# A change to a kernel

A Trainium2 kernel in Tile. Each change is traced through the code before it is run; then its result is given, and at the end why.

## The inputs

From the reference program:

~~~python
D_MODEL = 1024
BATCH = 1
SEQ = 1024
DEPTH = 1
DEC_BATCH = 8
DEC_SEQ = 8
PAST_LEN = 4096
PAGE_SIZE = 128
N_HEADS = 8
N_KV_HEADS = 2
HEAD_DIM = 64
GQA_GROUP = N_HEADS // N_KV_HEADS
IDX_HEADS = 8
IDX_DIM = 64
TOPK_MAX = 256
Q_BLOCK = 128
GLA_HEADS = 4
GLA_DK_TOT = D_MODEL // 2
GLA_DV_TOT = D_MODEL
GLA_DK = GLA_DK_TOT // GLA_HEADS
GLA_DV = GLA_DV_TOT // GLA_HEADS
GATE_RANK = 16
GATE_TAU = 16.0
GLA_CHUNK = 64
D_FF = 4 * D_MODEL
NORM_EPS = 1e-5
DN_ALPHA = (2 * DEPTH) ** 0.25
DN_BETA = (8 * DEPTH) ** -0.25
PROJ_SPLITS = (
    ('q_a', N_HEADS * HEAD_DIM),
    ('k_a', N_KV_HEADS * HEAD_DIM),
    ('v_a', N_KV_HEADS * HEAD_DIM),
    ('q_i', IDX_HEADS * IDX_DIM),
    ('k_i', IDX_DIM),
    ('w_i', IDX_HEADS),
    ('q_b', GLA_DK_TOT),
    ('k_b', GLA_DK_TOT),
    ('v_b', GLA_DV_TOT),
    ('g_b', GLA_DV_TOT),
    ('a_b', GATE_RANK),
    ('gate_a', D_MODEL),
    ('gate_b', D_MODEL),
)
kernel_name = 'dsa_gla_gated_hybrid_step'
def setup_inputs(seed: int = 0) -> dict:
    key = jax.random.key(seed)
    ks = jax.random.split(key, 24)
    f32 = jnp.float32
    n_pages = PAST_LEN // PAGE_SIZE
    used = DEC_BATCH * n_pages
    n_pool = used + max(1, used // 4)
    def nrm(k, shape, scale):
        return jax.random.normal(k, shape, f32) * scale
    page_table = jax.random.permutation(ks[0], n_pool)[:used].reshape(DEC_BATCH, n_pages).astype(jnp.int32)
    return {
        'x_prompt': nrm(ks[1], (BATCH, SEQ, D_MODEL), 1.0),
        'x_sample': nrm(ks[2], (DEC_BATCH, DEC_SEQ, D_MODEL), 1.0),
        'cache_k': nrm(ks[3], (DEPTH, n_pool, PAGE_SIZE, N_KV_HEADS, HEAD_DIM), 1.0),
        'cache_v': nrm(ks[4], (DEPTH, n_pool, PAGE_SIZE, N_KV_HEADS, HEAD_DIM), 1.0),
        'cache_kidx': nrm(ks[5], (DEPTH, n_pool, PAGE_SIZE, IDX_DIM), 1.0),
        'state_gla': nrm(ks[6], (DEPTH, DEC_BATCH, GLA_HEADS, GLA_DK, GLA_DV), 0.5),
        'page_table': page_table,
        'w_in': nrm(ks[7], (DEPTH, D_MODEL, D_IN), D_MODEL ** -0.5),
        'w_alpha2': nrm(ks[8], (DEPTH, GATE_RANK, GLA_DK_TOT), GATE_RANK ** -0.5),
        'b_alpha': nrm(ks[9], (DEPTH, GLA_DK_TOT), 0.1),
        'gla_norm_g': 1.0 + nrm(ks[10], (DEPTH, GLA_DV), 0.02),
        'w_attn_o': nrm(ks[11], (DEPTH, N_HEADS * HEAD_DIM, D_MODEL), (N_HEADS * HEAD_DIM) ** -0.5),
        'w_gla_o': nrm(ks[12], (DEPTH, GLA_DV_TOT, D_MODEL), GLA_DV_TOT ** -0.5),
        'w_out': nrm(ks[13], (DEPTH, D_MODEL, D_MODEL), DN_BETA * D_MODEL ** -0.5),
        'ln1_g': 1.0 + nrm(ks[14], (DEPTH, D_MODEL), 0.02),
        'ln1_b': nrm(ks[15], (DEPTH, D_MODEL), 0.02),
        'w_ff1': nrm(ks[16], (DEPTH, D_MODEL, D_FF), D_MODEL ** -0.5),
        'w_ff2': nrm(ks[17], (DEPTH, D_FF, D_MODEL), DN_BETA * D_FF ** -0.5),
        'ln2_g': 1.0 + nrm(ks[18], (DEPTH, D_MODEL), 0.02),
        'ln2_b': nrm(ks[19], (DEPTH, D_MODEL), 0.02),
    }
def setup_inputs(seed=0):
    import zlib
    import numpy as np
    out = dict(_drawn_inputs(seed))
    spreads = {}
    factors = {'gla_norm_g': 25.03,
     'ln1_g': 2.757,
     'ln1_b': 2.762,
     'ln2_g': 8.436,
     'ln2_b': 8.232,
     'cache_k': 3.815,
     'cache_v': 2.992,
     'cache_kidx': 3.147}
    for name, (base, spread) in spreads.items():
        noise = np.random.default_rng([zlib.crc32(name.encode()), seed]).standard_normal(out[name].shape)
        drawn = base * np.exp(spread * noise) if base else spread * noise
        out[name] = __import__('jax').numpy.asarray(drawn.astype(out[name].dtype))
    for name, factor in factors.items():
        out[name] = (out[name] * factor).astype(out[name].dtype)
    return out
~~~

## The kernel

This version passes the check below. Parts that the changes do not touch are left out, as marked.

~~~python
from collections import deque
from contextlib import ExitStack
import numpy as np
import concourse.bacc as bacc
import concourse.bass as bass
import concourse.tile as tile
from concourse import bass_utils, mybir
from concourse._compat import with_exitstack
from concourse.masks import make_identity
F32 = mybir.dt.float32
F32R = mybir.dt.float32r
BF = mybir.dt.bfloat16
# ... lines 13 to 18 left out
DRAM = bass.MemoryType.DRAM
P = 128
TP = 1024
TS = 64
T = TP + TS
KT = 8
NB = 8
PAST = 4096
KEYS = PAST + TS
HALF = 2048
SW = HALF + TS
NPOOL = 320
# ... lines 31 to 37 stand in the diff
ALPHA = 2.0 ** 0.25
# ... lines 39 to 49 stand in the diff
KAHEAD = 2
NGA = 2
# ... lines 52 to 58 stand in the diff
NAHL = 4
OBLATE = -9.0
GAHEAD = 2
BLEAD = 1
# ... lines 63 to 81 left out
def f32(ap):
    return ap.bitcast(F32)
def view(ap, offset, dims):
    return bass.AP(tensor=ap.tensor, offset=ap.offset + offset, ap=[list(d) for d in dims])
class Counted(Exception):
    pass
class Clock:
# ... lines 89 to 96 left out
        self.after = {}
# ... lines 98 to 102 left out
    def take(self, tile, name, tag, bufs):
        k = (name, self.seen.get((name, None), 0))
        self.seen[name, None] = k[1] + 1
        n = tile.tensor.name
        self.key[n] = k
        self.seen[k] = 0
        if self.uses:
            free = self.free.setdefault(tag, [0.0] * bufs)
            self.left[n] = (self.uses.get(k, 0), tag)
            if free:
                t = min(free)
                free.remove(t)
            else:
                t = self.t["pe"] + 3.0
                self.owed[tag] = self.owed.get(tag, 0) + 1
                self.short.append((tag, name))
            self.after[n] = t
        return tile
# ... lines 121 to 136 left out
    def span(ap):
# ... lines 138 to 141 left out
        lo = ap.offset % max(d[0][0], 1)
        return name, lo, lo + 1 + sum((c - 1) * abs(s) for s, c in list(d)[1:])
    def ready(self, ap):
        name, lo, hi = self.span(ap)
        return max((t for a, b, t in self.written.get(name, ()) if a < hi and b > lo), default=0.0)
    def bank(self, tile):
        name = tile.tensor.name
        self.psum.add(name)
        free = [i for i in range(8) if self.banks[i] is None or self.banks[i] not in self.pinned]
        i = min(free, key=lambda i: self.used.get(self.banks[i], 0.0))
        self.after[name] = self.used.get(self.banks[i], 0.0)
        self.banks[i] = name
# ... lines 154 to 161 left out
            return 0.069 + n * {"reciprocal": 0.00625, "tensor_tensor_scan": 0.0021}.get(op, 0.00104) + 0.06 * (aps > 3)
# ... lines 163 to 180 left out
    def note(self, e, op, a, k):
# ... lines 182 to 193 left out
        held = e in self.shared and self.locks(e, op, outs, ins)
# ... lines 195 to 217 left out
        for x in outs:
            name, lo, hi = self.span(x)
# ... lines 220 to 225 left out
        self.clock, self.raw, self.name = clock, raw, name
# ... lines 227 to 234 left out
    def __init__(self, clock, gen, engines=("dve", "act"), slack=2.0, margin=None):
        self.clock, self.gen, self.engines, self.slack = clock, gen, engines, slack
# ... lines 237 to 254 left out
class Order:
    def __init__(self, clock):
        self.clock = clock
        self.streams = []
    def add(self, gen, engines=("dve", "act"), slack=2.0, margin=None, at=None):
        s = Stream(self.clock, gen, engines, slack, margin)
        self.streams.insert(len(self.streams) if at is None else at, s)
# ... lines 262 to 264 left out
        while not all(s.done for s in list(until)):
# ... lines 266 to 283 left out
def hybrid_step(ctx, tc, A, O, uses):
    nc = tc.nc
    clock = Clock(uses)
    eng = [Engine(clock, r, n) for r, n in ((nc.tensor, "pe"), (nc.vector, "dve"), (nc.scalar, "act"), (nc.gpsimd, "pool"), (nc.sync, "sp"))]
    pe, dve, act, pool, sp = eng
    psum = ctx.enter_context(tc.tile_pool(name="psum", bufs=8, space=PSUM))
    dram = ctx.enter_context(tc.tile_pool(name="dram", bufs=1, space=DRAM))
    consts = ctx.enter_context(tc.tile_pool(name="consts", bufs=1))
    both = ctx.enter_context(tc.tile_pool(name="both", bufs=1))
    ctx.enter_context(tc.manual_schedule())
    qa_s = dram.tile([8, P, T], F32R, name="qa_s")
# ... lines 295 to 301 stand in the diff
        t = psum.tile([P, 512], F32, name=name, tag="bank", bufs=8)
        clock.bank(t)
        if pin:
            clock.pinned.add(t.tensor.name)
        return t
    def unpin(t):
# ... lines 308 to 314 stand in the diff
    lnp = const("lnp", [P, 4, 8])
    env = locals()
    with ExitStack() as ph:
        front(ph, tc, env, A, O)
    with ExitStack() as ph:
        back(ph, tc, env, A, O)
# ... lines 321 to 324 left out
def front(ph, tc, env, A, O):
    nc = tc.nc
    clock = env["clock"]
    pe, dve, act, pool, sp = env["eng"]
    bank, unpin, const, idf = env["bank"], env["unpin"], env["const"], env["idf"]
    qa_s, ka_s, va_s, ob_s, at_s, ga_s = (env[n] for n in ("qa_s", "ka_s", "va_s", "ob_s", "at_s", "ga_s"))
    pgs = ph.enter_context(tc.tile_pool(name="pgs", bufs=1))
    env["deep"] = 1 << 30
    env["alone"] = ()
    gpool = ph.enter_context(tc.tile_pool(name="csg", bufs=1))
    phase = ph.enter_context(ExitStack())
    cs = [phase.enter_context(tc.tile_pool(name="csa", bufs=1, reuse_waits="tile"))]
    order = Order(clock)
    def page(name, dt=F32, shape=None):
        return clock.take(pgs.tile(shape or [P, T], dt, name=name, tag="pg", bufs=NPG), name, "pg", NPG)
    def small(name, n=512, dt=F32, p=P):
        if n * (1 if dt == I8 else 4) <= 1024:
            return clock.take(pgs.tile([p, n], dt, name=name, tag="sh", bufs=NSH), name, "sh", NSH)
        return clock.take(pgs.tile([p, n], dt, name=name, tag="sm", bufs=NSM), name, "sm", NSM)
    def tiny(name, n=8, dt=F32, p=P):
        return clock.take(pgs.tile([p, n], dt, name=name, tag="ty", bufs=24), name, "ty", 24)
    def cst(name, shape, dt=F32):
        return clock.take(cs[0].tile(shape, dt, name=name, tag=name, bufs=1), name, "cst " + name, 1)
    def csg(name, shape, dt=F32):
        return clock.take(gpool.tile(shape, dt, name=name, tag=name, bufs=1), name, "csg " + name, 1)
    def sub(out, a, b, late=0.0):
        n = out.free_size() if callable(out.free_size) else out.free_size
        if clock.t["pool"] + 0.0021 * n < clock.t["dve"] + 0.00104 * n + late:
            pool.tensor_tensor(out, a, b, op=OP.subtract)
        else:
            dve.tensor_sub(out, a, b)
# ... lines 356 to 362 left out
    sp.dma_start(ptab, view(A["page_table"], 0, [[0, P], [32, 8], [1, 32]]))
    ptg = cst("ptg", [P, 2], I32)
    sp.dma_start(ptg, A["page_rows"])
    jobs = []
    wt = {}
    def w_load(i):
        src, kt, m = jobs[i][0]
        pages = []
        for k0 in range(0, kt, 1024 // m):
            kn = min(1024 // m, kt - k0)
            r = page(f"wr{i}_{k0}", F32, [P, kn, m])
            sp.dma_start(r, src[:, k0:k0 + kn, :])
            pages.append([r, None, kn])
        wt[i] = pages
    def w_split(i):
        for n, e in enumerate(wt[i]):
            r = e[0]
            h = page(f"wh{i}_{n}", F32R, list(r.shape))
            l = page(f"wl{i}_{n}", F32R, list(r.shape))
            act.activation(h, r, AF.Copy)
            sub(l, r, f32(h), WLATE if 1 < state["job"] < mix_at - 1 else 0.0)
            e[0], e[1] = h, l
    state = {"dma": 0, "split": 0, "job": 0}
# ... lines 386 to 406 left out
    for c, (c0, n) in enumerate(CH):
# ... lines 408 to 429 left out
    ci_s = [env["dram"].tile([P, 8192], F32, name=f"ci_s{i}") for i in range(2)]
# ... lines 431 to 452 left out
    for c, (c0, n) in enumerate(CH):
# ... lines 454 to 461 left out
    def iota_f(name, shape, pattern, base=0):
# ... lines 463 to 489 left out
    for _ in range(NGA):
# ... lines 491 to 529 left out
        c0, n = CH[c]
        ps = bank(name, True)
# ... lines 532 to 539 left out
        c0, n = CH[c]
# ... lines 541 to 589 left out
    def idx_prompt():
        yield lambda: s_wtok.done
        for grp in ((7,), (6,), (5,), (4, 2)):
            pg = page(f"sc{grp[0]}")
# ... lines 594 to 599 left out
        for h in range(8):
# ... lines 601 to 605 left out
            for e in range(2):
                r = ((h + e) % 2) * 64
                for b2 in range(2):
                    o = b2 * 64
                    src = q[r:r + 64, TP:T].rearrange("p (b q) -> p b q", q=8)[:, b2::2, :]
# ... lines 611 to 632 left out
    def idx_sample():
        dve.memset(ss[1][0:64, TP:T], NEG)
        def split(n):
            r = raw[n]
            h = page(f"kih{n}", F32R, [P, 1024])
            act.activation(h, f32(r), AF.Copy)
            sub(r, f32(r), f32(h), LATE_I)
            raw[n] = (h, r)
# ... lines 641 to 718 left out
    v_n = const("v_n", [TS, 2, P], F32R)
# ... lines 720 to 750 left out
        order.add(va_tail(vf.pop(0)), at=0)
# ... lines 752 to 771 left out
        def __init__(self, name, tiles, sign=0):
# ... lines 773 to 792 left out
    def fin(x, t, out, gte):
        w = x.shape[1]
        gt, eq = gte[:, :TP], gte[:, 2 * T:2 * T + TP]
# ... lines 796 to 842 left out
    def top_sample():
# ... lines 844 to 864 left out
        lo, hi, nx = g.m, gt_, gc
        dve.tensor_scalar(hi, g.u, 31, -1, op0=OP.arith_shift_right, op1=OP.bitwise_xor)
        dve.scalar_tensor_tensor(g.u, hi, 0x7fffffff, g.u, op0=OP.bitwise_and, op1=OP.bitwise_xor)
        dve.tensor_scalar(lo, g.u, 0xffff, None, op0=OP.bitwise_and)
        dve.tensor_scalar(lo, lo, 1.0, None, op0=OP.add)
        dve.tensor_scalar(hi, lo, 16, None, op0=OP.arith_shift_right)
        dve.tensor_scalar(nx, g.u, 16, None, op0=OP.arith_shift_right)
        dve.tensor_tensor(hi, hi, nx, op=OP.add)
        dve.tensor_scalar(hi, hi, 16, None, op0=OP.logical_shift_left)
        dve.tensor_scalar(lo, lo, 0xffff, None, op0=OP.bitwise_and)
        dve.tensor_tensor(nx, hi, lo, op=OP.bitwise_or)
# ... lines 876 to 883 left out
        ps = pairs(prt[:, 0:2])
# ... lines 885 to 889 left out
        gt = page("gts", I8, [P, 4 * T])[:, :SW]
# ... lines 891 to 901 left out
        ps = pairs(prt[:, 0:2])
# ... lines 903 to 969 left out
        act.activation(e, e, AF.Ln, bias=1.0)
# ... lines 971 to 993 left out
    def gla(h):
# ... lines 995 to 997 left out
        q, k, (va, vb, vs) = g["q"], g["k"], g["v"]
        ssq = csg(f"gss{h % 2}", [P, 9])
        yield [q, k]
        ps = bank("psas")
# ... lines 1002 to 1044 left out
        def quads(i):
# ... lines 1046 to 1049 left out
            at = small("gat", 512).rearrange("p (a b) -> p a b", b=P)
# ... lines 1051 to 1061 left out
        S = Sm = None
        at, kt = yield from quads(0)
        for ci in range(8):
# ... lines 1065 to 1082 left out
            if ci == 0:
                S = u
            else:
                S2 = small("S", 256)
                dve.scalar_tensor_tensor(S2, S, g["last"][:, ci:ci + 1], u, op0=OP.mult, op1=OP.add)
                S = S2
# ... lines 1089 to 1094 left out
            if ci == 3:
                at, kt = at2, kt2
# ... lines 1097 to 1104 left out
        for _ in range(4):
# ... lines 1106 to 1116 left out
    def g_job(h, j):
        def run(w):
# ... lines 1119 to 1121 left out
            for c in range(3):
                c0, n = CH[c]
                pg = yield from fmajor(w, c, f"gb{h}{j}_{c}")
# ... lines 1125 to 1127 left out
                for tt in range(c0 // P, (c0 + n + P - 1) // P):
                    x0 = tt * P - c0
# ... lines 1130 to 1150 left out
    def loadq(i):
        if i < len(units):
            qt, hp = units[i]
# ... lines 1154 to 1163 left out
    def at_load():
        yield lambda: s_gl.done and s_tp.done and state["job"] >= mark["start"]
        phase.close()
        cs[0] = ph.enter_context(tc.tile_pool(name="csb", bufs=1, reuse_waits="tile"))
# ... lines 1168 to 1170 left out
    def at_soft():
# ... lines 1172 to 1175 left out
        def norm(x):
            rc = tiny("rc", 1)
            dve.reciprocal(rc, x[3][:, 3:4])
            scale_rows(x[2][:, :(x[0][0] + 1) * P], rc)
            done.append((x[0], x[1], x[2]))
            if len(done) == 2:
                soft.append((x[0], [d[2] for d in done]))
                done.clear()
        done = []
        fly = deque()
        for i, (qt, hp) in enumerate(units):
# ... lines 1187 to 1197 left out
            for h in range(2):
# ... lines 1199 to 1212 left out
                fly.append(((qt, hp), h, p, mx))
# ... lines 1214 to 1216 left out
                if len(fly) > 2:
                    yield [fly[0][3][:, 3:4]]
                    norm(fly.popleft())
            if i == len(units) - 1:
                yield [fly[-1][3][:, 2:3]]
                expo(fly[-1])
                while fly:
                    yield [fly[0][3][:, 3:4]]
                    norm(fly.popleft())
    def at_pv():
        tails = deque()
        def tail(qt, hp, po):
# ... lines 1229 to 1235 left out
            hl = clock.take(cs[0].tile([P, 256], F32R, name="ahl", tag="ahl", bufs=NAHL), "ahl", "ahl", NAHL)
            act.activation(hl[0:64], o[:64], AF.Copy)
            sub(hl[64:128], o[:64], f32(hl[0:64]))
            yield [hl]
# ... lines 1240 to 1246 stand in the diff
                tails[0][1] = next(tails[0][0], None)
                if tails[0][1] is None:
                    tails.popleft()
        for _ in units:
            yield lambda: len(soft) > 0
            (qt, hp), pd = soft[0]
            vp = kv["v", hp // 2]
            po = bank("pov", True)[:, :256]
            pend = deque()
            def flush(kt, m, hl, last):
                for j in range(m):
                    for e in range(2):
                        pe.matmul(po, vp[:, kt + j], hl[:, e, 256 * j:256 * j + 256],
                                  start=kt + j + e == 0, stop=last and j == m - 1 and e == 1)
# ... lines 1261 to 1290 left out
    def job(src, run, cond=None):
# ... lines 1292 to 1303 left out
        for _ in range(n):
# ... lines 1305 to 1338 left out
    def ob_split():
        for c, (c0, n) in enumerate(BC[:2]):
            s = slice(c0, c0 + n)
            for k in range(8):
# ... lines 1343 to 1348 left out
                sub(l[:, s], f32(l[:, s]), f32(h[:, s]), late=OBLATE)
            flags.add(("ob", c))
    gts = {}
    def gt_load(f):
        if f < 8:
            gts[f] = page("mgt")
            sp.dma_start(gts[f][:, :BC[2][0]], ga_s[f][1][:, :BC[2][0]])
    def gated_job(f):
        def run(w):
# ... lines 1358 to 1360 left out
            gt = gts.pop(f)
            for c in range(2):
                c0, n = BC[c]
# ... lines 1364 to 1371 left out
                yield [gt]
                dve.scalar_tensor_tensor(gt[:, s], gt[:, s], 1.0, ps, op0=OP.add, op1=OP.mult)
            late.append(lambda: sp.dma_start(ga_s[f][1][:, :BC[2][0]], gt[:, :BC[2][0]]))
        return run
    for f in range(8):
        job((A["wgo"][f], 8, P), gated_job(f))
    at = {}
    mix_at = len(jobs)
    env["deep"] = mix_at - DEEP
    env["alone"] = (merge_at,)
# ... lines 1382 to 1388 stand in the diff
    sums = env["sums"] = []
    def gp_load(i):
# ... lines 1391 to 1397 stand in the diff
        f, c = divmod(i, 2)
        if c or i == 0:
            yield [x for k in range(4) for x in at[k, c]]
        if late and c == 0:
# ... lines 1402 to 1404 left out
        ps = bank("pma", True)[:, :BC[c][1]]
        r = [at[k, c] for k in range(4)]
        yield from mm3(ps, w[0], w[1], [x[0] for x in r], [x[1] for x in r])
        unpin(ps)
        g, t = gp.pop(i)
        dve.scalar_tensor_tensor(g, g, 1.0, ps, op0=OP.add, op1=OP.mult)
        if c:
            if f % 2 == 0:
                sums.append(env["xpage"](f"sum{f}"))
# ... lines 1414 to 1420 stand in the diff
    def mix_job(f):
        def run(w):
            for i in range(2 * f, 2 * f + 2):
                yield from mix(i, w)
        return run
    for f in range(8):
# ... lines 1427 to 1438 stand in the diff
                x_load(f + 2)
# ... lines 1440 to 1446 stand in the diff
            dve.scalar_tensor_tensor(z[:, f % 2], z[:, f % 2], ALPHA, ps, op0=OP.mult, op1=OP.add)
            if f == 1:
                pool.tensor_tensor(rsum, z[:, 0], z[:, 1], op=OP.add)
            elif f:
                pool.tensor_tensor(rsum, rsum, z[:, f % 2], op=OP.add)
# ... lines 1452 to 1454 left out
    for f in range(8):
        job((A["wout"][f], 8, P), project_job(f))
# ... lines 1457 to 1484 left out
    order.add(at_load(), at=0)
    order.add(ob_load(), engines=(), at=0)
    order.add(ob_split(), slack=1.0, at=2)
    s_pv = order.add(at_pv(), margin=M_PV, at=1)
    s_sf = order.add(at_soft(), margin=M_SF, at=2)
    env.update(ka_n=ka_n, v_n=v_n, ix_k=ix_k, ix_v=ix_v, p_b=p_b, p_q=p_q)
    order.run([s_ip, s_is])
    order.run(list(order.streams))
def back(ph, tc, env, A, O):
    nc = tc.nc
    pe, dve, act, pool, sp = env["eng"]
    clock, bank, unpin, const, lnp = (env[n] for n in ("clock", "bank", "unpin", "const", "lnp"))
    idf = env["idf"]
    order = Order(clock)
    at_s, ga_s = env["at_s"], env["ga_s"]
# ... lines 1500 to 1511 stand in the diff
        n = out.free_size() if callable(out.free_size) else out.free_size
        if clock.t["pool"] + 0.0021 * n < clock.t["dve"] + 0.00104 * n:
# ... lines 1514 to 1520 stand in the diff
    eps = const("eps", [P, 1])
    pool.memset(eps, 1e-5)
    live = []
    def task(gen):
        live[:] = [x for x in live if not x.done]
        live.append(order.add(gen, engines=(), at=len(live)))
        return gen
    class Weights:
        def __init__(self, name, make):
            self.name, self.make = name, make
            self.src, self.raw, self.t, self.split = [], deque(), {}, 0
            self.owed = {}
        def add(self, src, k):
            self.src.append((src, k))
            return len(self.src) - 1
        def load(self):
            i = self.split + len(self.raw)
            src, kt = self.src[i]
            rs = []
            if self is W and 3 <= i < 8:
                r = wide(f"{self.name}r{i}", F32, [P, 8, P])
                sp.dma_start(r, src)
                rs = [r[:, 0:4], r[:, 4:8]]
            for k in range(0, 0 if rs else kt, 4):
                r = clock.take(pgs.tile([P, 4, P], F32, name=f"{self.name}r{i}_{k}", tag="rw", bufs=NRW), f"{self.name}r{i}_{k}", "brw", NRW)
                sp.dma_start(r, src[:, k:k + 4, :])
# ... lines 1547 to 1549 left out
        def low(t, r):
            yield [f32(t[:, 0])]
            sub(t[:, 1], r, f32(t[:, 0]))
        def landed(self, n):
            return [r for rs in list(self.raw)[:n] for r in rs]
        def ahead(self, i, splits, raws):
            while self.split < min(i + splits + 1, len(self.src)):
                if not self.raw:
                    self.load()
                ts = self.t[self.split] = []
                for k, r in enumerate(self.raw.popleft()):
                    t = self.make(self.split)(f"{self.name}{self.split}_{k}", F32R, [P, 2, 4, P])
                    act.activation(t[:, 0], r, AF.Copy)
                    self.owed.setdefault(self.split, []).append(task(self.low(t, r)))
                    ts.append(t)
                self.split += 1
            while (n := self.split + len(self.raw)) < len(self.src) and sum(map(len, self.raw)) + self.src[n][1] // 4 <= raws:
                self.load()
        def get(self, i, splits=1, raws=4):
            self.ahead(i, splits, raws)
            ts = self.t.pop(i)
            for g in self.owed.pop(i):
                for _ in g:
                    pass
            return [t[:, 0, k, :] for t in ts for k in range(4)], [t[:, 1, k, :] for t in ts for k in range(4)]
    def w_tile(name, dt, shape):
        return clock.take(pgs.tile(shape, dt, name=name, tag="bw", bufs=NBW), name, "bbw", NBW)
    def place(i):
        return wide if (i < 8 or (1, 2) in normed) and i % 4 >= 2 else w_tile
    flags = set()
    W = Weights("w", place)
    V = Weights("v", lambda i: wide)
    def mm3(ps, w, r, ks=None):
# ... lines 1583 to 1589 left out
    mg, hc, acc = {}, {}, {}
    normed = set()
    def ln(c, z, s, gi, emit, tag):
        n = BC[c][1]
        last = z[7:] if c == 2 else []
        for k, x in enumerate([s] + last):
            yield [x]
            if k == 0:
# ... lines 1598 to 1604 stand in the diff
        for f in range(9):
            if f < 8:
                dve.tensor_tensor(z[f], z[f], pm[:, :n], op=OP.subtract)
            if q is not None:
# ... lines 1609 to 1612 left out
                act.activation((q if f > 1 else s3 if f else s2)[:, :n], z[f], AF.Square)
            yield ()
        dve.tensor_tensor(s2[:, :n], s2[:, :n], s3[:, :n], op=OP.add)
        yield [s2[:, :n]]
# ... lines 1617 to 1628 stand in the diff
        yield [r[:, :n]]
        run = []
        for f in range(10):
            if f < 8:
# ... lines 1633 to 1640 left out
    def norm(*a):
        norms.append(order.add(ln(*a), at=sum(not x.done for x in norms)))
# ... lines 1643 to 1647 left out
    def emit_h(c):
        n = BC[c][1]
        def emit(f, z, b):
            t = page(f"h{f}{c}") if c < 2 else xpage(f"h{f}{c}", F32R)
            act.activation(t[:, 0, :n], z, AF.Identity, bias=b)
            yield ()
            yield ()
            dve.scalar_tensor_tensor(t[:, 1, :n], z, b, f32(t[:, 0, :n]), op0=OP.add, op1=OP.subtract)
            hc[f, c] = (t[:, 0, :n], t[:, 1, :n])
        return emit
    def outputs(c, get, make):
        c0, n = BC[c]
        z, zt = [], []
        s = small("ls")
        def x_load(f):
            if f < 8:
                zt.append(make(f"z{f}{c}", F32))
                sp.dma_start(zt[-1][:, :, :n], A["xT"][f:f + 2, :, c0:c0 + n].rearrange("f p t -> p f t"))
        x_load(0)
        for f in range(8):
# ... lines 1668 to 1672 left out
            ps = bank("pwo", True)
            yield from mm3(ps[:, :n], w, [mg[k, c] for k in range(8)])
            unpin(ps)
            z.append(zt[f // 2][:, f % 2, :n])
            yield [z[f]]
# ... lines 1678 to 1684 stand in the diff
        raw, zs = ([x[f][:, i, :BC[c][1]] for f in range(4) for i in range(2)] for c, x in ((1, env["sums"]), (0, env["resid"])))
        for _ in range(7):
            W.load()
        W.ahead(0, 0, NRW)
        for f in range(8):
            st = page(f"mg{f}")[:, :, :BC[1][1]]
            act.activation(st[:, 0], raw[f], AF.Copy, scale=0.5)
            dve.scalar_tensor_tensor(st[:, 1], raw[f], 0.5, f32(st[:, 0]), op0=OP.mult, op1=OP.subtract)
            mg[f, 1] = (st[:, 0], st[:, 1])
        norm(0, zs, env["rsum"], 0, emit_h(0), 1)
# ... lines 1695 to 1697 left out
    kraw, vraw = {}, {}
    tall = own("tall", [P, 4, TS])
# ... lines 1700 to 1702 left out
    def k_load(n):
# ... lines 1704 to 1706 left out
        r = wide(f"ckr{n}", F32)
        for b2 in range(2):
            x = (2 * p + b2) * 32 + ch * 4
            _, regs = nc.values_load_multi_w_load_instructions(ix_k[0:1, x:x + 4], engines=(mybir.EngineType.SP,))
            clock.t["sp"] += 0.36
            for i in range(4):
                clock.t["sp"] += 0.15
                sp.dma_start(r[:, b2, i * P:(i + 1) * P], A["kT"][bass.ds(regs[i], P), :])
        kraw[n] = r
    def k_split(n):
        r = kraw.pop(n)
        h = wide(f"ckh{n}")
        l = wide(f"ckl{n}")
# ... lines 1720 to 1723 left out
    def v_load(n):
        if n >= 32:
            return
        p, blk = divmod(n, 8)
        r = wide(f"cvr{n}", F32)
        for b2 in range(2):
# ... lines 1730 to 1732 left out
        vraw[n] = r
    def at_scores():
# ... lines 1735 to 1750 left out
        for p in range(4):
# ... lines 1752 to 1766 left out
            S = [None] * 4 + [own("ast", [P, TS], bufs=2)]
            mx = own("amx", [P, 9], bufs=2)
            sm = own("asm", [P, 8], bufs=2)
            def scores(ps, n, kb, k0, mcol):
                first = True
                for b2 in range(2):
# ... lines 1773 to 1776 left out
                    first = False
# ... lines 1778 to 1780 left out
                so, si = S[i][:, k0 - 1024 * i:k0 - 1024 * i + n], ps[:, :n]
# ... lines 1782 to 1784 left out
            for qq in range(4):
                yield lambda: len(used) >= 4 * (p - 1) + qq
                S[qq] = xpage(f"as{p}{qq}", F32, [P, 1024])
                for e in range(2):
# ... lines 1789 to 1796 left out
                    scores(ps, 512, [(h[:, b2], l[:, b2]) for b2 in range(2)], qq * 1024 + e * 512, qq * 2 + e)
            for n in range(p * 8, p * 8 + VAHEAD):
# ... lines 1799 to 1801 left out
            scores(ps, TS, [(ka_n[:, 0], ka_n[:, 1])] * 2, PAST, 8)
            dve.tensor_reduce(sm[:, 0:1], mx, axis=AX.X, op=OP.max)
            dve.tensor_scalar(sm[:, 1:2], sm[:, 0:1], -0.125, None, op0=OP.mult)
            yield [sm[:, 1:2]]
            for i in range(5):
                act.activation(S[i], S[i], AF.Exp, scale=0.125, bias=sm[:, 1:2], accum_out=sm[:, 2 + i:3 + i])
                yield ()
            yield [sm]
            dve.tensor_reduce(sm[:, 7:8], sm[:, 2:7], axis=AX.X, op=OP.add)
            dve.reciprocal(sm[:, 7:8], sm[:, 7:8])
            for b2 in range(2):
                dve.tensor_copy(rcs[:, 2 * p + b2:2 * p + b2 + 1], sm[64 * b2:64 * b2 + 64, 7:8])
            blocks.append(S)
    def at_values():
        for p in range(4):
# ... lines 1817 to 1823 stand in the diff
                    pe.transpose(pt[:m, j * P:(j + 1) * P], src[:, j * m:(j + 1) * m], idf)
# ... lines 1825 to 1857 stand in the diff
            os_ = []
            for b2 in range(2):
                t = small("sa1")[:, :256]
                act.activation(t[:64], po[b2][64:128], AF.Copy)
                dve.tensor_tensor(t[:64], po[b2][0:64], t[:64], op=OP.add)
                o = small("sa2")[:, :P]
                dve.tensor_tensor(o[:64], t[:64, :P], t[:64, P:], op=OP.add)
                dve.tensor_scalar(o[:64], o[:64], rcs[:, 2 * p + b2:2 * p + b2 + 1], None, op0=OP.mult)
                os_.append(o)
            for b2 in range(2):
                b = 2 * p + b2
                yield [os_[b2][:64]]
                pt = bank("pso")
                pe.transpose(pt[:, :TS], os_[b2][:64], idf[:64, :64])
# ... lines 1872 to 1874 left out
        yield [tall]
        hl = [small(f"tahl{e}", F32R)[:, :4 * TS] for e in range(2)]
        t2 = tall.rearrange("p h q -> p (h q)")
        act.activation(hl[0], t2, AF.Copy)
# ... lines 1879 to 1885 stand in the diff
        V.add(A["wao"][f], 4)
    for f in range(8):
        V.add(A["wout"][f], 8)
    c20, n2 = BC[2]
    def merge():
        yield lambda: "samples" in flags and "gated" in flags
        yield [at_s[2]]
# ... lines 1893 to 1899 stand in the diff
        for k in range(4):
            t = wide(f"at{k}")
            sp.dma_start(f32(t[:, :, :n2]), f32(at_s[2][k * P:(k + 1) * P, :, :n2]))
            at.append((t[:, 0, :n2], t[:, 1, :n2]))
        gates(0), gates(1)
        def split(f):
            g = gt.pop(f)[:, 0, :n2]
            t = xpage(f"mg{f}2", F32R)
            act.activation(t[:, 0, :n2], g, AF.Copy, scale=0.5)
            dve.scalar_tensor_tensor(t[:, 1, :n2], g, 0.5, f32(t[:, 0, :n2]), op0=OP.mult, op1=OP.subtract)
            mg[f, 2] = (t[:, 0, :n2], t[:, 1, :n2])
        for f in range(8):
            yield V.landed(1 if f else 2)
            w = V.get(f, 1, 1)
            yield [w[1][3]] + [x for k in range(4) for x in at[k]]
            ps = bank("pma", True)
            yield from mm3(ps[:, :n2], w, at)
            unpin(ps)
            g, t = (gt[f][:, i, :n2] for i in range(2))
            yield [g]
            dve.scalar_tensor_tensor(g, g, 1.0, ps[:, :n2], op0=OP.add, op1=OP.mult)
            pool.tensor_tensor(g, g, t, op=OP.add)
            yield [g]
            split(f)
            gates(f + 2)
        yield from outputs(2, lambda f: V.get(8 + f, 1, 2), wide)
    def ff1_unit(w, f, c, a):
        n = BC[c][1]
        ps = bank("pf1", True)
# ... lines 1929 to 1931 left out
    def ff1_out(ps, f, c, a):
        n = BC[c][1]
# ... lines 1934 to 1950 left out
        ps = bank("pf2", True)
# ... lines 1952 to 1967 left out
        c0, n = BC[c]
# ... lines 1969 to 1973 left out
    def gated():
        ob, gt = [], {}
# ... lines 1976 to 1989 left out
        for f in range(8):
# ... lines 1991 to 1993 left out
            yield from mm3(ps[:, :n2], w, ob)
            unpin(ps)
            yield [g]
            dve.scalar_tensor_tensor(g, g, 1.0, ps[:, :n2], op0=OP.add, op1=OP.mult)
# ... lines 1998 to 2000 left out
    def units(cc, k0, np_, get):
# ... lines 2002 to 2008 left out
        for f in range(8):
            w = get(np_ + f)
            for c in cc:
                n = BC[c][1]
                z[c].append((yield from ff2_unit(w, f, c, a, np_, k0 == 0)))
                if k0 + np_ == 32:
# ... lines 2015 to 2018 left out
                    if f == 7:
                        norm(c, z[c], s[c][:, :n], 2, emit_y(c), 2)
    def feed_weights(k0, np_):
        i0 = len(W.src)
        for f in range(np_):
            W.add(A["wff1"][k0 + f], 8)
        for f in range(8):
            W.add(A["wff2"][f][:, k0:k0 + np_, :], np_)
        return i0, k0
    first0 = [feed_weights(k0, NP0) for k0 in range(0, 32, NP0)]
    gated_at = len(W.src)
# ... lines 2030 to 2040 stand in the diff
    order.add(at_values(), margin=M_VA)
    order.add(at_scores(), margin=M_SC)
    order.add(merge(), margin=M_SD)
    order.add(main(), engines=())
# ... lines 2045 to 2047 left out
def arrange(inp):
    f = {k: np.asarray(v) for k, v in inp.items()}
    cont = np.ascontiguousarray
    x = np.concatenate([f["x_prompt"].reshape(TP, 1024), f["x_sample"].reshape(TS, 1024)], 0)
# ... lines 2052 to 2063 left out
    a = {
        "xT": cont(x.T.reshape(KT, P, T)),
# ... lines 2066 to 2085 left out
def build(arrays, uses):
    nc = bacc.Bacc("TRN2", target_bir_lowering=False, num_devices=1, dynamic_dma_scratch_size=SCRATCH)
    A = {k: nc.dram_tensor(k, v.shape, mybir.dt.from_np(v.dtype), kind="ExternalInput").ap() for k, v in arrays.items()}
# ... lines 2089 to 2111 left out
~~~

## The check

Each version is built for the chip and then run in the instruction-level simulator with its race detector on. The run must end, and the outputs must be finite and agree with the reference within bounds. A version can fail by a data race, a semaphore race, a deadlock, NaN or inf, wrong values, a read of memory that it has not written, or a refusal by the build. The simulator fills memory that was never written with NaN and refuses most reads of bytes that still belong to an earlier tile. Tile gives a tile its slot at its first write; tiles of one tag take their slots in the order in which the code first writes them, while other ready work may be reordered; a deadlock over slots is found when the kernel is built.

## Change 1, to the kernel above

~~~diff
--- before.py
+++ after.py
@@ -31,7 +31,8 @@
 TOPK = 256
 CH = ((0, 384), (384, 384), (768, 320))
 BC = ((0, 384), (384, 352), (736, 352))
-NP0 = 8
+NM = BC[0][1]
+NP0 = 4
 NP1 = 4
 BIG = float(2.0 ** 100)
 NEG = -3.0e38
@@ -39,11 +40,11 @@
 NPG = 34
 QIS = 4
 NPX = 8
-NBP = 32
-NBS = 6
+NBP = 25
+NBS = 7
 NRW = 6
 NBW = 5
-NCW = 8
+NCW = 13
 KFIRST = 6
 NSM = 6
 NSH = 6
@@ -52,7 +53,7 @@
 IAHEAD = 3
 IFROM = 7
 LATE_I = 1.5
-VAHEAD = 1
+VAHEAD = 2
 SCRATCH = 4096
 OBLEAD = 1
 OBFLY = 3
@@ -295,7 +296,7 @@
     ka_s = [dram.tile([P, T], F32R, name=f"ka_s{h}") for h in range(4)]
     va_s = [dram.tile([P, 1024], F32R, name=f"va_s{h}") for h in range(2)]
     ob_s = [dram.tile([P, T], F32, name=f"ob_s{f}") for f in range(8)]
-    at_s = [dram.tile([512, 2, 384], F32R, name=f"at_s{c}") for c in range(3)]
+    at_s = [dram.tile([512, 2, NM], F32R, name=f"at_s{c}") for c in range(3)]
     ga_s = [dram.tile([2, P, T], F32, name=f"ga_s{f}") for f in range(8)]
     mk_s = dram.tile([P, 2 * T], BF, name="mk_s")
     def bank(name, pin=False):
@@ -308,7 +309,7 @@
         clock.pinned.discard(t.tensor.name)
     def const(name, shape, dt=F32):
         return consts.tile(shape, dt, name=name, tag=name, bufs=1)
-    def xpage(name, dt=F32, shape=(P, 2, 384)):
+    def xpage(name, dt=F32, shape=(P, 2, NM)):
         return clock.take(both.tile(list(shape), dt, name=name, tag="px", bufs=NPX), name, "px", NPX)
     idf = const("idf", [P, P])
     make_identity(nc, idf)
@@ -1240,7 +1241,7 @@
             for c, (c0, n) in enumerate(BC):
                 lo, hi = max(qt * P, c0), min(qt * P + P, c0 + n)
                 for e in range(2 if lo < hi else 0):
-                    sp.dma_start(view(f32(at_s[c]), 2 * hp * 64 * 768 + e * 384 + lo - c0, [[768, 64], [64 * 768, 2], [1, hi - lo]]),
+                    sp.dma_start(view(f32(at_s[c]), (4 * hp * 64 + e) * NM + lo - c0, [[2 * NM, 64], [128 * NM, 2], [1, hi - lo]]),
                                  f32(hl[e * 64:e * 64 + 64].rearrange("p (h q) -> p h q", q=P)[:, :, lo - qt * P:hi - qt * P]))
         def step():
             while tails and all(clock.ready(x) <= clock.t["pe"] + 0.3 for x in tails[0][1]):
@@ -1382,7 +1383,7 @@
     def branch_load(c):
         n = BC[c][1]
         for k in range(4):
-            t = page(f"at{k}{c}", F32R, [P, 2, 384])
+            t = page(f"at{k}{c}", F32R, [P, 2, NM])
             sp.dma_start(f32(t[:, :, :n]), f32(at_s[c][k * P:(k + 1) * P, :, :n]))
             at[k, c] = (t[:, 0, :n], t[:, 1, :n])
     gp = {}
@@ -1391,7 +1392,7 @@
         if i < 16:
             f, c = divmod(i, 2)
             c0, n = BC[c]
-            t = page("mgp", F32, [P, 2, 384])
+            t = page("mgp", F32, [P, 2, NM])
             gp[i] = t[:, 0, :n], t[:, 1, :n]
             sp.dma_start(t[:, :, :n], ga_s[f][:, :, c0:c0 + n].rearrange("i p t -> p i t"))
     def mix(i, w):
@@ -1414,7 +1415,7 @@
             dve.tensor_tensor(sums[-1][:, f % 2, :BC[c][1]], g, t, op=OP.add)
             return
         dve.tensor_tensor(g, g, t, op=OP.add)
-        m = page(f"mg{f}", F32R, [P, 2, 384])
+        m = page(f"mg{f}", F32R, [P, 2, NM])
         act.activation(m[:, 0], g, AF.Copy, scale=0.5)
         dve.scalar_tensor_tensor(m[:, 1], g, 0.5, f32(m[:, 0]), op0=OP.mult, op1=OP.subtract)
         mg.append((m[:, 0], m[:, 1]))
@@ -1427,12 +1428,12 @@
         job((A["wao"][f], 4, P), mix_job(f))
     mg, zt = [], {}
     resid = env["resid"] = []
-    rsum = env["rsum"] = env["both"].tile([P, 384], F32, name="rsum", tag="rsum", bufs=1)
+    rsum = env["rsum"] = env["both"].tile([P, NM], F32, name="rsum", tag="rsum", bufs=1)
     project_at = len(jobs)
     def x_load(f):
         if f < 8:
             zt[f] = env["xpage"](f"zx{f}")
-            sp.dma_start(zt[f], A["xT"][f:f + 2, :, 0:384].rearrange("f p t -> p f t"))
+            sp.dma_start(zt[f], A["xT"][f:f + 2, :, 0:NM].rearrange("f p t -> p f t"))
     def project_job(f):
         def run(w):
             if f % 2 == 0:
@@ -1440,7 +1441,7 @@
             elif late:
                 late.popleft()()
             yield [mg[7][1]]
-            ps = bank("pwo", True)[:, :384]
+            ps = bank("pwo", True)[:, :NM]
             yield from mm3(ps, w[0], w[1], [x[0] for x in mg], [x[1] for x in mg])
             unpin(ps)
             z = zt[f - f % 2]
@@ -1500,12 +1501,12 @@
     ka_n, v_n, ix_k, ix_v, p_b, p_q = (env[n] for n in ("ka_n", "v_n", "ix_k", "ix_v", "p_b", "p_q"))
     pgs = ph.enter_context(tc.tile_pool(name="bpg", bufs=1, reuse_waits="tile"))
     def page(name, dt=F32R):
-        return clock.take(pgs.tile([P, 2, 384], dt, name=name, tag="pg", bufs=NBP), name, "bpg", NBP)
+        return clock.take(pgs.tile([P, 2, NM], dt, name=name, tag="pg", bufs=NBP), name, "bpg", NBP)
     xpage = env["xpage"]
     def wide(name, dt=F32R, shape=(P, 2, 512)):
         return clock.take(pgs.tile(list(shape), dt, name=name, tag="cw", bufs=NCW), name, "bcw", NCW)
     def small(name, dt=F32):
-        return clock.take(pgs.tile([P, 384], dt, name=name, tag="sm", bufs=NBS), name, "bsm", NBS)
+        return clock.take(pgs.tile([P, NM], dt, name=name, tag="sm", bufs=NBS), name, "bsm", NBS)
     def own(name, shape, dt=F32, bufs=1):
         return clock.take(pgs.tile(shape, dt, name=name, tag=name, bufs=bufs), name, "own " + name, bufs)
     def sub(out, a, b):
@@ -1514,7 +1515,7 @@
             pool.tensor_tensor(out, a, b, op=OP.subtract)
         else:
             dve.tensor_sub(out, a, b)
-    for name, shape, bufs in (("cw", [P, 2, 512], NCW), ("pg", [P, 2, 384], NBP), ("sm", [P, 384], NBS), ("bw", [P, 2, 512], NBW)):
+    for name, shape, bufs in (("cw", [P, 2, 512], NCW), ("pg", [P, 2, NM], NBP), ("sm", [P, NM], NBS), ("bw", [P, 2, 512], NBW)):
         pgs.tile(shape, F32, name=f"first_{name}", tag=name, bufs=bufs)
     on = own("on", [P, P])
     pool.memset(on, 1.0 / 1024)
@@ -1598,7 +1599,8 @@
                 pm = bank("plm")
             pe.matmul(pm[:, :n], on, x, start=k == 0, stop=k == len(last))
         s2 = small("ls2")
-        off = sorted({0, P, n - P})
+        off = [*range(0, n - P, P), n - P]
+        m = len(off)
         yield [pm[:, :n]]
         s3 = small("ls3")
         q = None
@@ -1617,12 +1619,12 @@
         pv = bank("plv")
         for j, o in enumerate(off):
             pe.matmul(pv[:, j:j + 1], s2[:, o:o + P], on[:, :1], start=True, stop=True)
-        yield [pv[:, :3]]
+        yield [pv[:, :m]]
         r3 = clock.take(pgs.tile([P, 4], F32, name="lr", tag="r3", bufs=2), "lr", "r3", 2)
-        act.activation(r3[:, :3], pv[:, :3], AF.Sqrt, bias=eps)
-        yield [r3[:, :3]]
-        dve.reciprocal(r3[:, :3], r3[:, :3])
-        yield [r3[:, :3]]
+        act.activation(r3[:, :m], pv[:, :m], AF.Sqrt, bias=eps)
+        yield [r3[:, :m]]
+        dve.reciprocal(r3[:, :m], r3[:, :m])
+        yield [r3[:, :m]]
         r = bank("plr", True)
         for j, o in enumerate(off):
             pe.matmul(r[:, o:o + P], r3[:, j:j + 1].to_broadcast([P, P]), idf, start=True, stop=True)
@@ -1678,7 +1680,10 @@
             dve.scalar_tensor_tensor(z[f], z[f], ALPHA, ps[:, :n], op0=OP.mult, op1=OP.add)
             if f < 7 or c < 2:
                 add(s[:, :n], z, f)
-        norm(c, z, s[:, :n], 0, emit_h(c), 1)
+        if c == 1:
+            held.append((c, z, s[:, :n], 0, emit_h(c), 1))
+        else:
+            norm(c, z, s[:, :n], 0, emit_h(c), 1)
     for f in range(8):
         W.add(A["wout"][f], 8)
     def project():
@@ -1817,7 +1822,7 @@
             yield lambda: len(blocks) > 0
             S = blocks.popleft()
             po = [bank(f"pob{b2}", True)[:, :256] for b2 in range(2)]
-            def part(n, src, vb, first, last):
+            def turn(n, src):
                 m = P if n > 1 else TS
                 pt = bank("pst")
                 for j in range(n):
@@ -1825,33 +1830,51 @@
                 pl = xpage("ptl", F32R, [P, 4, 2, 2, 64])
                 p4 = pt[:m, :n * P].rearrange("p (j b r) -> p j b r", j=n, b=2)
                 act.activation(pl[:m, :n, :, 0, :], p4, AF.Copy)
-                dve.tensor_sub(pl[:m, :n, :, 1, :], p4, f32(pl[:m, :n, :, 0, :]))
-                yield [pl[:m, :n]] + vb
+                def low():
+                    yield [f32(pl[:m, :n, :, 0, :])]
+                    dve.tensor_sub(pl[:m, :n, :, 1, :], p4, f32(pl[:m, :n, :, 0, :]))
+                return n, m, pl, task(low())
+            def split(n):
+                r = vraw.pop(n)
+                vb, tasks = [], []
+                for b2 in range(2):
+                    yield [r[:, b2]]
+                    t = wide(f"cv{n}{b2}")
+                    act.activation(t[:, 0], r[:, b2], AF.Copy)
+                    vb.append(t)
+                    def low(t=t, x=r[:, b2]):
+                        yield [f32(t[:, 0])]
+                        sub(t[:, 1], x, f32(t[:, 0]))
+                    tasks.append(task(low()))
+                return [t.rearrange("p e (j d) -> p e j d", j=4) for t in vb], vb, tasks
+            def product(pl, vb, first, last):
+                n, m, pl, low = pl
+                vb, ts, tasks = vb
+                for g in [low] + tasks:
+                    for _ in g:
+                        pass
+                yield [pl[:m, :n]] + ts
                 pl = pl.rearrange("p j b l r -> p j b (l r)")
                 for b2 in range(2):
                     for j in range(n):
                         pe.matmul(po[b2].rearrange("p (l d) -> p l d", l=2), pl[:m, j, b2], vb[b2][:m, :, j, :],
                                   start=first and j == 0, stop=last)
+            ahead = None
             for blk in range(8):
                 n = p * 8 + blk
-                r = vraw.pop(n)
-                vb = []
-                for b2 in range(2):
-                    yield [r[:, b2]]
-                    t = wide(f"cv{n}{b2}")
-                    act.activation(t[:, 0], r[:, b2], AF.Copy)
-                    vb.append(t)
-                for b2 in range(2):
-                    t = vb[b2]
-                    yield [f32(t[:, 0])]
-                    sub(t[:, 1], r[:, b2], f32(t[:, 0]))
+                vb = yield from split(n)
                 if blk + VAHEAD < 8:
                     v_load(n + VAHEAD)
                 x0 = (blk % 2) * 512
-                yield from part(4, S[blk // 2][:, x0:x0 + 512], [t.rearrange("p e (j d) -> p e j d", j=4) for t in vb], blk == 0, False)
+                pl = turn(4, S[blk // 2][:, x0:x0 + 512])
                 if blk % 2:
                     used.append(0)
-            yield from part(1, S[4], [v_n[:, :, None, :]] * 2, False, True)
+                if ahead:
+                    yield from product(*ahead, blk == 1, False)
+                ahead = pl, vb
+            pl = turn(1, S[4])
+            yield from product(*ahead, False, False)
+            yield from product(pl, ([v_n[:, :, None, :]] * 2, [], []), False, True)
             for b2 in range(2):
                 unpin(po[b2])
             yield po
@@ -1879,7 +1902,7 @@
         dve.tensor_sub(hl[1], t2, f32(hl[0]))
         for g in range(2):
             for e in range(2):
-                pool.dma_start(view(f32(at_s[2]), g * 256 * 768 + e * 384 + 288, [[768, 64], [64 * 768, 4], [1, TS]]),
+                pool.dma_start(view(f32(at_s[2]), (g * 512 + e) * NM + n2 - TS, [[2 * NM, 64], [128 * NM, 4], [1, TS]]),
                                f32(hl[e][g * 64:g * 64 + 64].rearrange("p (h q) -> p h q", h=4)))
         flags.add("samples")
     for f in range(8):
@@ -1893,7 +1916,7 @@
         gt = {}
         def gates(f):
             if f < 8:
-                gt[f] = wide(f"gt{f}", F32, [P, 2, 384])
+                gt[f] = wide(f"gt{f}", F32, [P, 2, NM])
                 sp.dma_start(gt[f][:, :, :n2], ga_s[f][:, :, c20:c20 + n2].rearrange("i p t -> p i t"))
         V.load(), V.load()
         at = []
@@ -2030,11 +2053,13 @@
     for f in range(8):
         W.add(A["wgo"][f], 8)
     first1 = [feed_weights(k0, NP1) for k0 in (0, 0, *range(NP1, 32, NP1))]
+    held = []
     def main():
         yield from project()
         flags.add("start")
         for i0, k0 in first0:
             yield from units((0,), k0, NP0, lambda f: W.get(i0 + f))
+        norm(*held.pop())
         yield from gated()
         for n, (i0, k0) in enumerate(first1):
             yield from units(((1,), (2,), (1, 2))[min(n, 2)], k0, NP1, lambda f: W.get(i0 + f, *((2, NRW) if (1, 2) in normed else ())))
~~~

### Trace

1. Hunks in order.
- Constants: `NM` = 384, `NP0` 8→4, `NBP` 32→25, `NBS` 6→7, `NCW` 8→13, `VAHEAD` 1→2. Tags pg, sm, cw of the back pool.
- `at_s`, `xpage`, `branch_load`, `gp_load`, `mix`, `rsum`, `x_load`, `project_job`, `page`, `small`, `first_*`, `gates`: literal 384 becomes `NM`.
- Two `at_s` views: strides and offsets rewritten in `NM`.
- `ln`: `off` built differently; literal 3 becomes `m`.
- `outputs`: for `c == 1` the `norm` arguments go into `held`; `main` pops them after the `first0` loop.
- `at_values`: `part` becomes `turn`, `split` and `product`; low halves become tasks and the product lags one block. Tags px, cw, bank.

2. Shapes. `BC[0][1]` is 384, so `NM` is the same number everywhere; those hunks alter no bytes.

3. Front view of `at_s`. Old offset: 2·hp·64·768 + e·384 = 98304·hp + 384·e. New: (256·hp + e)·384, the same. Strides 2·NM = 768 and 128·NM = 49152 = 64·768. The sample view: g·512·384 = 196608·g = g·256·768, and `n2 - TS` = 352 − 64 = 288. Identical addresses.

4. `off`. For n = 384: `range(0, 256, 128)` gives 0, 128, then 256; the old set was {0, 128, 256}. For n = 352: `range(0, 224, 128)` gives 0, 128, then 224; the old set was {0, 128, 224}. So m = 3, inside `r3` of [P, 4], and every column read from `pv` is written by a matmul. Columns 224..255 are written twice by the same engine with equal values, as they were.

5. Space. pg falls by 7·3072 = 21504 bytes, sm grows by 1536, cw by 5·4096 = 20480. Net +512 bytes per partition. The visible back tags: cw 53248 + pg 76800 + sm 10752 + bw 20480 + rw 12288 + px 8·4352 = 34816, total 208384. Constants and own tiles are partly left out, so the full total cannot be formed; the scratch is only `SCRATCH = 4096` of 229376, which leaves 225280. There is slack of about 16.5 KiB for the rest, and the growth is small.

6. `held` scope. `outputs` names `held`, and `held = []` is assigned later in `back`, before `order.run`. `outputs` runs only as part of a generator, so the name is bound. Is it filled before `held.pop()`? `project()` must call `outputs(1, ...)`, in unprinted lines; `mg[f, 1]` is made just before and `norm(0, ...)` covers chunk 0 separately, which fits. Chunk 2 goes through `merge`, still to `norm` at once. `first1[0]` is the first user of chunk 1 and comes after `norm(*held.pop())`.

7. `NP0 = 4`. `first0` now holds 8 entries of 4 + 8 sources. `W.add(A["wff2"][f][:, k0:k0 + np_, :], np_)` gives kt = 4, one raw and one split tile, the shape that `NP1 = 4` already uses. `i0` is taken from `len(W.src)`, so later indices shift consistently. `k0 == 0` starts the sum, and k0 = 28 gives `k0 + np_ == 32`. The order of `W.get` stays that of `W.add`: first0, wgo, first1. For bw, wff1 needs two tiles per source and one source ahead: four of `NBW` = 5.

8. pg with 25 slots. In `project`: `mg` 8, z of chunk 1 4, h of chunk 0 8: 20, if `make` for chunk 1 is `page`. In `first0`: h0 8, held z 4, four activations, four accumulator pages: 20, and 24 with a second group of activations. With the old `NP0` = 8 and h1 made early, the count was 8 + 8 + 8 + 4 = 28 under 32. After `first0`: accumulators 4, z1 4, h1 growing to 8 as z1 drains, plus what `gated` takes (eight `ob` pages, if they are pages): at most about 24 before further gates. The lines of `gated` and `units` that allocate are left out; the visible count fits.

9. sm with 7. The held `ls` stays alive through `first0`; that is the one added slot. `sa1`, two `sa2`, `ls2`, `ls3` and the running sum of `units` join it: 7. Whether the two `ln` streams overlap with the `sa` tiles depends on lines left out. No printed line shows an excess.

10. `at_values`, cw. At block n before its low halves have run: raws n, n+1, n+2 (3), `cv` of n−1 and n (4): 7. In the next `split`, raw n may still be unread by `sub`, giving raws n, n+1, n+2, `cv` n and n+1: 7, then `v_load(n+3)` makes 8. Would the key tiles still fit? Earlier the peak was two raws and two `cv` in 8 slots, so keys passed with 4 left; 8 + 4 = 12 of 13. That closes.

11. Loading order. `at_scores` loads p·8 and p·8+1 with `VAHEAD` 2; blocks 0..5 load n+2 and blocks 6, 7 load none. Each `vraw.pop(n)` finds its entry once, block 7 included.

12. px. `turn` takes a `ptl` while the previous one waits in `ahead`: two live. S tiles: four per p, with the first of the next p made beside them, and the others replaced only as `used` grows. `used.append(0)` now follows the emitted transposes of that S rather than its products, and nothing later reads S: `low` reads `p4` in PSUM. So 5 + 2 = 7 of 8 once `sums` and `resid` are released.

13. Do the low halves land before the matmuls? `product` drains `[low] + tasks` to exhaustion before its matmuls, so `pl[..., 1, :]` and `t[:, 1]` are written in emission order ahead of their readers. `low(t=t, x=r[:, b2])` binds per pass, and each `turn` call has its own `pl`, `p4`. Draining a generator that a stream also holds is what `Weights.get` does; a finished generator just ends. Engines are legal: `dve.tensor_sub` has one PSUM input, and `sub` reads only SBUF when it may go to Pool.

14. PSUM. `pst` is unpinned and now read by a later task. Could two `pst` plus pinned tiles exhaust 8 banks? `product` forces the older task, so at most two remain with `po` 2; tasks sit at the head of the streams. Four banks stay for the other streams. Tile's own tracking orders ScalarE and VectorE on the bank.

15. Accumulation. Five products per pair: blocks 0..6 inside the loop, 7 and S[4] after. At blk = 1 the flag `blk == 1` is True and `ahead` is block 0, so `start` is set at j = 0 only. Block 7 gets `False, False`, the last `False, True`. Correction: that is nine products, 8 + 1, each once. The v_n call gives ts = [] and tasks = [], with m = 64, n = 1, matching `turn(1, S[4])`.

16. Weighing. Addresses are unchanged, the pipelined low halves are closed by the drain loop in `product`, and cw and px fit. The riskiest access is the delayed read of `p4`, closed by `for g in [low] + tasks`. The residual risk is a slot deadlock over pg or sm in unprinted allocations around `gated`. The forecast is a pass.

Verdict before the run: it passes the check (chance of passing: 75 in 100).

### Result

The version passed the check.

## Why change 1 passed

A near version deadlocked:

~~~text
DeadlockException: Deadlock detected!
Tile a30_13031 (needed by I-13038, InstActivation from kernel.py::231) is waiting for a slot of tag 'pg' of pool 'bpg' (bufs=23); all of that tag's slots are held by a00_12785, a10_12841, a20_12914, acc00_12365, acc20_12487, acc40_12581, acc60_12690, h00_11967, h01_12180, h10_11970, h11_12183, h20_11974, h21_12194, h30_11978, h31_12198, h40_11982, h41_12208, h50_11986, h51_12226, h60_11990, h61_12236, h70_11994, h71_12240.
If the tiles on a line above must be live at the same time, raise bufs= for their tag or give some of them another tag.
  line 2100, in kernel: nc = build(arrays, uses)[0]
  line 2093, in build: with tile.TileContext(nc) as tc:
~~~

From that version to this one (the hunks that bear on the fault; 6 others are left out):

~~~diff
--- before.py
+++ after.py
@@ -41,9 +41,9 @@
 QIS = 4
 NPX = 8
-NBP = 23
-NBS = 6
+NBP = 25
+NBS = 7
 NRW = 6
 NBW = 5
-NCW = 8
+NCW = 13
 KFIRST = 6
 NSM = 6
@@ -1681,5 +1681,8 @@
             if f < 7 or c < 2:
                 add(s[:, :n], z, f)
-        norm(c, z, s[:, :n], 0, emit_h(c), 1)
+        if c == 1:
+            held.append((c, z, s[:, :n], 0, emit_h(c), 1))
+        else:
+            norm(c, z, s[:, :n], 0, emit_h(c), 1)
     for f in range(8):
         W.add(A["wout"][f], 8)
@@ -2033,4 +2054,5 @@
         W.add(A["wgo"][f], 8)
     first1 = [feed_weights(k0, NP1) for k0 in (0, 0, *range(NP1, 32, NP1))]
+    held = []
     def main():
         yield from project()
@@ -2038,4 +2060,5 @@
         for i0, k0 in first0:
             yield from units((0,), k0, NP0, lambda f: W.get(i0 + f))
+        norm(*held.pop())
         yield from gated()
         for n, (i0, k0) in enumerate(first1):
~~~

The risk is tag `pg` of the back pool, cut from 32 to `NBP = 25` slots. The rule comes from the message: pages that must live together need at least that many slots.

The near version ran `norm` for chunk 1 at once, so `h01` to `h71` were taken before the first accumulator page: the numbers in the message run from `h01_12180` to `h71_12240`, below `acc00_12365`. Its 23 slots held eight chunk-0 `h` pages, eight chunk-1 `h` pages, four `acc` pages and `a00`, `a10`, `a20`. The fourth activation, `a30`, found no slot. The chunk-0 `h` pages serve until `first0` ends, the chunk-1 ones are first used in `first1`, and the three activations likely wait for a product that also needs `a30`. Nothing could be freed.

Here `held.append((c, z, s[:, :n], 0, emit_h(c), 1))` defers that work, and `norm(*held.pop())` runs it after the `first0` loop. The held `z` takes four pages if `make` is `page` (left out), so the loop needs 8 + 4 + 4 + 4 = 20.

Without the deferral the bare demand is 8 + 8 + 4 + 4 = 24, which 25 would also meet by count. Deferral with 23 slots, or 25 slots alone, is not run, so the message does not separate the two edits.

On a chip. No chip run of this version is shown, and a pass in the simulator leaves that open.

The trace in hindsight. The forecast was right. Step 8 decided it: its 20 pages, 24 with a second activation group, stay under 25, and the message confirms four `acc` pages and eight `h` pages per chunk. Step 16 ranked the delayed read of `p4` as riskiest, while the near version's failure lay in `pg`; it kept `pg` only as residual risk.

Step 15 opens with "Five products per pair", which is wrong, and corrects it to nine itself. Step 6 rested on the left-out call of `outputs(1, ...)`, step 8 on `make` and the `ob` pages, step 9 on left-out `small` users. Step 10 inferred room for keys from the older size and left out the `wide` weight and `merge` tiles. The pass settles these doubts for the build and simulator.

To carry over. When a pool tag loses slots, count the pages that must live together in each phase, including results made early for a later phase, and check whether deferring their producer swaps them for fewer pages.
